# A change to a kernel

A Trainium2 kernel in Tile. Each change is traced through the code before it is run; then its result is given, and at the end why.

## The inputs

From the reference program:

~~~python
D_MODEL = 1024
BATCH = 1
SEQ = 2048
DEPTH = 1
CHUNK = 64
EPS = 1e-6
D_MLSTM = D_MODEL // 2
D_RGLRU = D_MODEL // 2
D_SSD = D_MODEL // 2
D_MIX = D_MLSTM + D_RGLRU + D_SSD
MLSTM_HEADS = 4
MLSTM_HEAD_DIM = D_MLSTM // MLSTM_HEADS
RGLRU_BLOCKS = 8
RGLRU_BLOCK_DIM = D_RGLRU // RGLRU_BLOCKS
RGLRU_C = 8.0
SSD_HEAD_DIM = 64
SSD_HEADS = D_SSD // SSD_HEAD_DIM
SSD_GROUPS = 2
SSD_STATE = 128
SSD_CONV_CH = D_SSD + 2 * SSD_GROUPS * SSD_STATE
CONV_WIDTH = 4
FFN_CONV_WIDTH = 3
D_FF = 2816
IN_SIZES = (D_MLSTM, D_MLSTM, MLSTM_HEADS, MLSTM_HEADS, D_RGLRU, D_RGLRU, D_SSD, SSD_CONV_CH, SSD_HEADS)
D_IN = D_MLSTM * 2 + MLSTM_HEADS * 2 + D_RGLRU * 2 + D_SSD + SSD_CONV_CH + SSD_HEADS
kernel_name = "hymba_mlstm_rglru_ssd_convffn_sandwich"
_first_inputs = setup_inputs
~~~

The reference program's inputs, by name, type and shape:

~~~text
x: float32 [1, 2048, 1024]
norm_mix_pre: float32 [1, 1024]
norm_mix_post: float32 [1, 1024]
norm_ffn_pre: float32 [1, 1024]
norm_ffn_post: float32 [1, 1024]
w_in: float32 [1, 1024, 3600]
conv_m_w: float32 [1, 4, 512]
conv_m_b: float32 [1, 512]
w_q_m: float32 [1, 4, 128, 128]
w_k_m: float32 [1, 4, 128, 128]
w_v_m: float32 [1, 4, 128, 128]
b_i_m: float32 [1, 4]
b_f_m: float32 [1, 4]
norm_m: float32 [1, 512]
conv_r_w: float32 [1, 4, 512]
conv_r_b: float32 [1, 512]
w_a_r: float32 [1, 8, 64, 64]
b_a_r: float32 [1, 512]
w_x_r: float32 [1, 8, 64, 64]
b_x_r: float32 [1, 512]
lam_r: float32 [1, 512]
conv_s_w: float32 [1, 4, 1024]
conv_s_b: float32 [1, 1024]
dt_bias_s: float32 [1, 8]
a_log_s: float32 [1, 8]
d_skip_s: float32 [1, 8]
norm_s: float32 [1, 512]
w_out: float32 [1, 1536, 1024]
w_up: float32 [1, 1024, 5632]
conv_f_w: float32 [1, 3, 5632]
conv_f_b: float32 [1, 5632]
w_down: float32 [1, 2816, 1024]
~~~

## The kernel

This version passes the check below. Parts that the changes do not touch are left out, as marked.

~~~python
import math
from contextlib import ExitStack
import concourse.bass as bass
import concourse.tile as tile
from concourse import mybir
from concourse.masks import make_identity
from concourse._compat import with_exitstack
F32 = mybir.dt.float32
F32R = mybir.dt.float32r
AF = mybir.ActivationFunctionType
ALU = mybir.AluOpType
P = 128
S = 2048
D = 1024
KT = D // P
TH = 1024
NHALF = S // TH
NCH = TH // P
DFF = 2816
NFF = DFF // P
# ... lines 21 to 29 left out
PRE_D, PRE_D_AT = [(i, j) for i in range(2) for j in range(11)], 20
PRE_B, PRE_U = 11, (8, 11, 14, 17)
# ... lines 32 to 37 left out
NA, ZX, W_AT, S_AT = 2, 5, 0, 1
# ... lines 39 to 41 left out
LAST_K = (3, 2, 4, 1, 0, 5, 9, 6, 8, 7, 11, 10)
# ... lines 43 to 54 left out
NPAR = _n
@with_exitstack
def tile_hymba_layer(ctx: ExitStack, tc: tile.TileContext, io, out, scr):
# ... lines 58 to 60 left out
    def c_tile(shape, name, dt=F32):
        return const.tile(shape, dt, name=name, tag=name)
# ... lines 63 to 65 left out
    def halves(n, k):
        return [c_tile([P, k, NCH], f"{n}{half}") for half in range(NHALF)]
    gt = halves("gt", 20)
    cs = halves("cs", 4)
# ... lines 70 to 79 left out
        nc.scalar.activation(junk, src, AF.Square, accum_out=ss)
        nc.scalar.activation(ss, ss, AF.Sqrt, scale=scale, bias=epst)
        nc.vector.reciprocal(ss, ss)
    def winograd_diffs(out, b11, b12, b21, b22):
        nc.vector.tensor_tensor(out[:, 0], b12, b11, op=ALU.subtract)
        nc.gpsimd.tensor_tensor(out[:, 2], b22, b12, op=ALU.subtract)
        nc.vector.tensor_tensor(out[:, 1], b22, out[:, 0], op=ALU.subtract)
        nc.vector.tensor_tensor(out[:, 3], out[:, 1], b21, op=ALU.subtract)
    def split3(pss, lhs, rhs, first, last):
        lh, ll = lhs
        rh, rl = rhs
        a = nc.tensor.matmul(pss, lh, rh, start=first, stop=False, skip_group_check=True)
        nc.tensor.matmul(pss, lh, rl, start=False, stop=False, skip_group_check=True)
        nc.tensor.matmul(pss, ll, rh, start=False, stop=last, skip_group_check=True)
        return a
    class Product:
        def __init__(self, hp, sp, rp, pu, src, nm, banks, raws=3, cs=4, cps=4):
# ... lines 97 to 103 left out
        def bank(self, nm):
            return self.pu.tile([P, 512], F32, name=nm, tag="pu", bufs=self.banks)
        def parts(self, pool, src, nm, tag, bufs, lo_eng):
            hi = pool.tile([P, 512], F32R, name=nm + "h", tag=tag, bufs=bufs)
            self.last = nc.scalar.activation(hi, src, AF.Copy).ins
            lo = pool.tile([P, 512], F32R, name=nm + "l", tag=tag, bufs=bufs)
            lo_eng.tensor_tensor(lo, src, hi.bitcast(F32), op=ALU.subtract)
            return hi, lo
        def sub(self, nm, a, b, op=ALU.subtract):
            t = self.rp.tile([P, 512], F32, name=nm, tag="T", bufs=self.raws + 2)
            nc.vector.tensor_tensor(t, a, b, op=op)
            return t
        def whole_block(self, name, pool, nm):
            hi, lo = (
                pool.tile([P, 4, 512], F32R, name=nm + name + q, tag="H" + name, bufs=2) for q in "hl"
# ... lines 119 to 122 left out
        def block(self, half, k, name, lo_eng, pool=None, raw=None):
            n = f"{self.nm}A{half}_{k}{name}"
            i, j = int(name[1]) - 1, int(name[2]) - 1
            rp, tag, bufs = raw or (self.rp, "T", self.raws + 2)
            r = rp.tile([P, 512], F32, name=n, tag=tag, bufs=bufs)
            t0 = half * TH + i * 512
# ... lines 129 to 134 left out
            hi, lo = self.H[k][name]
            nc.scalar.activation(hi, r, AF.Copy)
            lo_eng.tensor_tensor(lo, r, hi.bitcast(F32), op=ALU.subtract)
        def sums(self, half, k):
            n = f"{self.nm}S{half}_{k}"
            t0 = half * TH
# ... lines 141 to 144 left out
            a11, a12, a21, a22 = r1[:, 0:512], r2[:, 0:512], r1[:, 512:], r2[:, 512:]
            h = self.H[k]
            s1 = self.sub(n + "s1", a21, a22, ALU.add)
            h["s1"] = self.parts(self.sp("s1"), s1, n + "s1", "Hs1", 8, nc.gpsimd)
            s2 = self.sub(n + "s2", s1, a11)
            h["s2"] = self.parts(self.sp("s2"), s2, n + "s2", "Hs2", 8, nc.gpsimd)
            s4 = self.sub(n + "s4", a12, s2)
            h["s4"] = self.parts(self.sp("s4"), s4, n + "s4", "Hs4", 8, nc.vector)
            s3 = self.sub(n + "s3", a11, a21)
            h["s3"] = self.parts(self.sp("s3"), s3, n + "s3", "Hs3", 8, nc.gpsimd)
        def presum(self, half, k, pools, with_parts):
            (rp, rt, rb), (cp, ct, cb) = pools
            n = f"{self.nm}Q{half}_{k}"
            t0 = half * TH
            r = [rp.tile([P, 2, 512], F32, name=n + q, tag=rt, bufs=rb) for q in "ab"]
            for j in range(2):
                nc.sync.dma_start(r[j].rearrange("p a b -> p (a b)"), self.src[4 * j + k, :, t0 : t0 + TH])
            a11, a21, a12, a22 = r[0][:, 0], r[0][:, 1], r[1][:, 0], r[1][:, 1]
            if with_parts:
                for name, src in (("a11", a11), ("a12", a12), ("a22", a22)):
                    eng = nc.gpsimd if k % 2 else nc.vector
                    self.H[k][name] = self.parts(self.hp, src, n + name, "H" + name, 8, eng)
            c = cp.tile([P, 512], F32, name=n + "c", tag=ct, bufs=cb)
            nc.vector.tensor_tensor(c, a11, a21, op=ALU.subtract)
            nc.vector.tensor_tensor(a21, a21, a22, op=ALU.add)
            nc.vector.tensor_tensor(a11, a21, a11, op=ALU.subtract)
            nc.vector.tensor_tensor(a12, a12, a11, op=ALU.subtract)
            def store():
                for i, q in enumerate((a21, a11, c, a12)):
                    nc.sync.dma_start(self.summed[half, i, :, k], q)
            return store
        def summed_of(self, half, name):
            i = int(name[1]) - 1
            for q in range(2):
                r = self.rp.tile([P, 2, 512], F32, name=f"{self.nm}S{half}_{q}{name}r", tag="raw", bufs=self.raws)
                self.load = nc.sync.dma_start(r, self.summed[half, i, :, 2 * q : 2 * q + 2]).ins
                for j in range(2):
                    k = 2 * q + j
                    eng = nc.vector if k % 2 else nc.gpsimd
                    self.H[k][name] = self.parts(
                        self.sp(name), r[:, j], f"{self.nm}S{half}_{k}{name}", "H" + name, 8, eng
                    )
        def all_sums(self, half):
            t0 = half * TH
            pool = self.sp("s3")
            s3 = [None] * 4
            def entry(k, name, src, eng):
                self.H[k][name] = self.parts(self.sp(name), src, f"{self.nm}S{half}_{k}{name}", "H" + name, 8, eng)
            for k in (0, 1, 3, 2):
                n = f"{self.nm}S{half}_{k}"
                if k in (0, 3):
                    r = [self.rp.tile([P, 2, 512], F32, name=n + q, tag="raw", bufs=self.raws) for q in "ab"]
                    for j in range(2):
                        dst = r[j].rearrange("p a b -> p (a b)")
                        nc.sync.dma_start(dst, self.src[4 * j + k, :, t0 : t0 + TH])
                    (a11, a21), (a12, a22) = ((q[:, 0], q[:, 1]) for q in r)
                else:
                    a = []
                    for q in range(4):
                        t = pool.tile([P, 512], F32, name=f"{n}r{q}", tag="Hs3", bufs=8)
                        o = t0 + 512 * (q % 2)
                        nc.sync.dma_start(t, self.src[4 * (q // 2) + k, :, o : o + 512])
                        a.append(t)
                    a11, a21, a12, a22 = a
                nc.vector.tensor_tensor(a22, a21, a22, op=ALU.add)
                entry(k, "s1", a22, nc.gpsimd if k % 2 else nc.vector)
                if k in (0, 3):
                    nc.vector.tensor_tensor(a21, a11, a21, op=ALU.subtract)
                    s3[k] = a21
                else:
                    s3[k] = self.sub(n + "s3", a11, a21)
                nc.vector.tensor_tensor(a11, a22, a11, op=ALU.subtract)
                entry(k, "s2", a11, nc.gpsimd if k % 2 else nc.vector)
                nc.vector.tensor_tensor(a12, a12, a11, op=ALU.subtract)
                entry(k, "s4", a12, nc.vector)
                yield
# ... lines 221 to 227 stand in the diff
            nc.sync.dma_start(rb, w_ap[:, 2:4, :])
            b11, b21, b22, b12 = ra[:, 0], ra[:, 1], rb[:, 0], rb[:, 1]
            w = {}
            def ent(n, src):
                eng = nc.vector if n in on_dve else nc.gpsimd
                if self.wp1 is not None and n in (("T1", "T2") if sums_first else ("b11", "b21")):
                    w[n] = self.parts(self.wp1, src, nm + n, "w1", 4, eng)
                else:
                    w[n] = self.parts(tp, src, nm + n, "w", self.ws, eng)
# ... lines 237 to 251 stand in the diff
                ent("T4", T4)
                ent("b21", b21)
            return w
        def last_unit(self, tp, w, nm, after):
            ca = tp.tile([P, TH], F32, name=nm + "ca", tag="c", bufs=self.cs)
            cb = tp.tile([P, TH], F32, name=nm + "cb", tag="c", bufs=self.cs)
            def product(wn, hn):
                pss = self.bank(nm + hn)
                for k in range(4):
                    sl = slice(k * P, (k + 1) * P)
                    split3(pss, (w[wn][0][:, sl], w[wn][1][:, sl]), self.H[k][hn], k == 0, k == 3)
                return pss
            def t(n):
                return (self.kp or tp).tile([P, 512], F32, name=nm + n, tag="cp", bufs=4)
            def step(dst, a, b, op=ALU.add):
                with tc.high_priority(offset=EVAC):
                    nc.vector.tensor_tensor(dst, a, b, op=op)
                return dst
            P1 = product("b11", "a11")
            p1 = t("p1")
            with tc.high_priority(offset=EVAC):
                nc.scalar.activation(p1, P1, AF.Copy)
            P2 = product("b21", "a12")
            step(ca[:, 0:512], P2, p1)
            P6 = product("T2", "s2")
            u2 = step(p1, P6, p1)
            P7 = product("T3", "s3")
            u3 = step(t("u3"), P7, u2)
            P4 = product("T4", "a22")
            step(ca[:, 512:], u3, P4, ALU.subtract)
            after(0, ca, cb)
            P5 = product("T1", "s1")
            step(cb[:, 512:], P5, u3)
            step(u2, P5, u2)
            after(1, ca, cb)
            P3 = product("b22", "s4")
            step(cb[:, 0:512], P3, u2)
            after(2, ca, cb)
            return ca, cb
        def unit(self, tp, w, nm, after=None, sums_first=False):
            H = self.H
            def product(pss, wn, hn, first):
                for k in range(4):
                    sl = slice(k * P, (k + 1) * P)
                    split3(pss, (w[wn][0][:, sl], w[wn][1][:, sl]), H[k][hn], first and k == 0, k == 3)
                done.append(hn)
            def keep(src, n2):
                c_ = (self.kp or tp).tile([P, 512], F32, name=nm + n2, tag="cp", bufs=self.cps)
                nc.scalar.activation(c_, src, AF.Copy)
                return c_
            done = []
            def step():
                if after is not None:
                    after(done[-1])
            ca = tp.tile([P, TH], F32, name=nm + "ca", tag="c", bufs=self.cs)
            cb = tp.tile([P, TH], F32, name=nm + "cb", tag="c", bufs=self.cs)
            if sums_first:
                Z, X, W, U, Y, V = (self.bank(nm + n) for n in "ZXWUYV")
# ... lines 310 to 321 left out
                with tc.high_priority(offset=EVAC):
                    p1 = keep(Y, "p1")
                u2 = (self.kp or tp).tile([P, 512], F32, name=nm + "u2", tag="cp", bufs=self.cps)
# ... lines 325 to 338 left out
            X, Y, Z, V = (self.bank(nm + n) for n in "XYZV")
            product(X, "b11", "a11", True)
            with tc.high_priority(offset=EVAC):
                p1 = keep(X, "p1")
# ... lines 343 to 350 left out
            with tc.high_priority(offset=EVAC):
                p5 = keep(Z, "p5")
            step()
            product(X, "T2", "s2", False)
            with tc.high_priority(offset=EVAC):
                u2 = keep(X, "u2")
# ... lines 357 to 362 left out
            with tc.high_priority(offset=EVAC):
                u3 = keep(X, "u3")
# ... lines 365 to 368 left out
    def conv(tp, c_, taps, bias, tail, half, nm, bufs=4):
        n = len(taps)
        u = tp.tile([P, TH], F32, name=nm, tag="c", bufs=bufs)
        nc.scalar.activation(u, c_, AF.Identity, scale=taps[n - 1], bias=bias)
        for sh in range(1, n):
            w_ = taps[n - 1 - sh]
            nc.vector.scalar_tensor_tensor(
                u[:, sh:], c_[:, 0 : TH - sh], w_, u[:, sh:], op0=ALU.mult, op1=ALU.add
            )
            if half > 0:
                nc.vector.scalar_tensor_tensor(
                    u[:, 0:sh], tail[:, n - 1 - sh :], w_, u[:, 0:sh], op0=ALU.mult, op1=ALU.add
                )
        if half < NHALF - 1:
            nc.vector.tensor_copy(tail, c_[:, TH - (n - 1) : TH])
        return u
    late = []
    def store_late(dst, src, eng=nc.sync):
# ... lines 387 to 396 left out
            return rg.tile([P, *dims], F32, name=nm, tag="cp", bufs=cps)
# ... lines 398 to 452 left out
        nc.scalar.activation(e, ax, AF.Exp, scale=-1.0)
# ... lines 454 to 471 left out
    def load_wo(k, raw=None):
        hp, np_ = wo_pool[:2]
        par = prep_pool[2]
        pool, tag, bufs = raw or ((np_, "nraw", 1) if k < 4 else (wo_pool[2], "raw", 2))
        src = pool.tile([P, D], F32, name=f"wor{k}", tag=tag, bufs=bufs)
# ... lines 477 to 490 left out
    def phase_i():
        c1 = ExitStack()
        ip = c1.enter_context(tc.tile_pool(name="ip", bufs=1))
        hx = ExitStack()
        hp = hx.enter_context(tc.tile_pool(name="hp", bufs=1, reuse_waits="tile", side="right"))
# ... lines 496 to 498 left out
        rp = cx.enter_context(tc.tile_pool(name="rp", bufs=1))
        px_ = ExitStack()
        pu = px_.enter_context(tc.tile_pool(name="pu", bufs=1, space=PSUM))
# ... lines 502 to 511 left out
        par = ip.tile([P, NPAR], F32, name="par", tag="par")
# ... lines 513 to 518 left out
        tails = ip.tile([P, 16, 3], F32, name="tails", tag="tails")
        prod = Product(hp, lambda n: sp, rp, pu, scr["hT"], "i", 6)
        prod.whole, prod.ws = True, 18
        def norm_tile(pool, tt, xt, bufs, blocks=None):
# ... lines 523 to 540 left out
            def store():
                nc.sync.dma_start(scr["hT"][:, :, tt * P : (tt + 1) * P].rearrange("k p t -> p k t"), hT)
# ... lines 543 to 550 left out
            def bank(n):
                return ps.tile([P, 512], F32, name=f"{n}{half}", tag=ptag, bufs=2 if ptag == "px" else 1)
# ... lines 553 to 626 left out
        def t_units(half, tp, tu, between=None, tail=None, w=None):
# ... lines 628 to 681 left out
            def weights(ci):
                src = io["win_n0"] if ci == 0 else io["win_n"][ci - 1]
                ncol = src.shape[2]
                w = []
                for kh in range(2):
                    nm = f"n{half}_{ci}{kh}"
                    hi, lo = place(nm + "h", ncol), place(nm + "l", ncol)
                    early = ci == chunks[0] or chunks[0] == half == 0
                    for q in range(2 if early else 1):
                        ks = slice(2 * q, 2 * q + 2) if early else slice(0, 4)
                        if early:
                            raw = rp.tile([P, 2, ncol], F32, name=f"{nm}r{q}", tag="raw", bufs=prod.raws)
                        else:
                            raw = pools[-1].tile([P, 4, ncol], F32, name=nm + "r", tag="nraw", bufs=rbufs)
                        nc.sync.dma_start(raw, src[:, kh * 4 + ks.start : kh * 4 + ks.stop])
                        nc.scalar.activation(hi[:, ks], raw, AF.Copy)
                        (nc.vector if half == 0 or early else nc.gpsimd).tensor_tensor(
                            lo[:, ks], raw, hi[:, ks].bitcast(F32), op=ALU.subtract
                        )
                    w.append((hi, lo))
                return w, ncol
# ... lines 703 to 738 left out
        def open_pool(ctx_, nm, side="left"):
            return ctx_.enter_context(tc.tile_pool(name=nm, bufs=1, reuse_waits="tile", side=side))
# ... lines 741 to 849 left out
    def prep(tt, ps, tag, bufs=2):
        bp, ident, _ = prep_pool
        def short(nm, dt=F32):
            return bp.tile([P, 4, P], dt, name=f"{nm}{tt}", tag="cp", bufs=CPS)
# ... lines 854 to 868 left out
        nc.scalar.activation(r, r, AF.Sqrt, scale=1.0 / P, bias=epst)
# ... lines 870 to 893 left out
    def out_weights():
        wo_pool.append(wo_ctx.enter_context(tc.tile_pool(name="wp", bufs=1, reuse_waits="tile", side="right")))
# ... lines 896 to 898 left out
    def phase_m(c1, hx, rest, psum, gates):
        mp = c1.enter_context(tc.tile_pool(name="mp", bufs=1, reuse_waits="tile"))
        cp = c1.enter_context(tc.tile_pool(name="mc", bufs=1, reuse_waits="tile"))
# ... lines 902 to 910 left out
            def tile(self, shape, dt, name, tag, bufs):
                if tag == "rw":
                    return bpp.tile(shape, dt, name=name, tag="c", bufs=4)
                if tag in ("r10", "r11", "mt"):
                    return bpp.tile(shape, dt, name=name, tag="cp", bufs=CPS)
                n = math.prod(shape[1:])
                v = self.big[0 : shape[0], self.used : self.used + n]
                self.used += n
                assert self.used <= D
                return v.rearrange("p (a b) -> p a b", a=shape[1]) if len(shape) == 3 else v
        ps = c1.enter_context(tc.tile_pool(name="pm", bufs=1, space=PSUM, reuse_waits="tile"))
        psum.append(ps)
        def bank(nm, tag, bufs=1):
            return ps.tile([P, 512], F32, name=nm, tag=tag, bufs=bufs)
        def t2(nm, shape, tag, bufs):
            return mp.tile(list(shape), F32, name=nm, tag=tag, bufs=bufs)
        def keep(nm, shape):
            return cp.tile(list(shape), F32, name=nm, tag=nm)
# ... lines 929 to 935 left out
        par = keep("mpar", [P, NPAR])
# ... lines 937 to 986 left out
        def mlstm_pre(h, g, loaded, st):
# ... lines 988 to 1000 left out
            W = t2(nm + "W", [P, 2], "Wk", 3)
# ... lines 1002 to 1202 left out
        first = []
# ... lines 1204 to 1213 left out
        def add(gen, n, p0, p1, then=None):
# ... lines 1215 to 1231 left out
    first = phase_i()
    NJ = NFF // 2
    NU = 8
    dram = ctx.enter_context(tc.tile_pool(name="dram", bufs=1, space=bass.MemoryType.DRAM))
    aS = dram.tile([NU, P, NJ, 7, P], F32, name="aS", tag="aS")
    W = {}
# ... lines 1238 to 1267 left out
    def phase_b(up_prod, first):
        ctx2 = ExitStack()
        bp = ctx2.enter_context(tc.tile_pool(name="bp", bufs=1, reuse_waits="tile"))
# ... lines 1271 to 1280 left out
        def mix(tt, y):
            pm = [up_prod.bank(f"mix{tt}_{n}") for n in range(2)]
            order = [(n, k) for n in range(2) for k in range(12)]
            if tt == 0:
                order = [(n, k) for k in range(12) for n in range(2)]
            if tt == NT - 1:
                order = [(n, k) for k in LAST_K for n in range(2)]
# ... lines 1288 to 1292 left out
        def post(tt, pm):
# ... lines 1294 to 1296 left out
            s2 = uh.tile([P, 1], F32, name=f"bs{tt}b", tag="bs", bufs=4)
# ... lines 1298 to 1325 left out
            nc.sync.dma_start(scr["h2T"][:, :, ts_].rearrange("k p t -> p k t"), hT)
        nxt = first
        NT = S // P
        posts = []
        pm = store = None
        for tt in range(NT):
            cur = nxt
# ... lines 1333 to 1337 left out
            rest = mix(tt, cur)
            prev, pm = pm, next(rest)
            if tt + 1 < NT:
                nxt = next(coming)
                for _ in rest:
                    pass
            if tt >= 1:
                posts.append(post(tt - 1, prev))
                next(posts[-1])
                next(posts[-1])
            for _ in rest:
                pass
            if store is not None:
                store()
                store = None
            if PRE_B <= tt < PRE_B + 4:
                store = up_prod.presum(0, tt - PRE_B, ((bp, "uraw", 2), (bp, "us", 1)), True)
        ctx2.close()
        wo_ctx.close()
        return posts[-1], post(NT - 1, pm)
    def phase_u(prod, post_14, post_15):
        c1 = ExitStack()
        up = c1.enter_context(tc.tile_pool(name="up", bufs=1, reuse_waits="tile"))
        us = {
            n: c1.enter_context(tc.tile_pool(name="u" + n, bufs=1, reuse_waits="tile"))
            for n in ("s3", "s4", "s2", "s1")
        }
        uw = c1.enter_context(tc.tile_pool(name="uw", bufs=1, reuse_waits="tile"))
        rp = c1.enter_context(tc.tile_pool(name="urp", bufs=1, reuse_waits="tile"))
        par = up.tile([P, 176], F32, name="upar", tag="upar")
        nc.sync.dma_start(par, io["par"][:, COLS["cfw"][0] : COLS["cfw"][0] + 176])
        ftail = up.tile([P, 2 * NFF, 2], F32, name="ftail", tag="ftail")
        prod.sp, prod.rp, prod.kp = us.get, rp, up
        def next_half(n):
            if n[0] == "s":
                prod.summed_of(1, n)
            else:
                for k in range(4):
                    prod.block(1, k, n, nc.gpsimd if k % 2 else nc.vector)
        w = prod.weights(uw, io["wup_u"][0], "uw0_0", False, ("b21", "b22"))
        prod.summed_of(0, "s1")
        with tc.issue_after(prod.last):
            next(post_15)
        with tc.issue_after(prod.load):
            next(post_14, None)
        for n in ("s2", "s4", "s3"):
            prod.summed_of(0, n)
        def finish_b(n):
            if n == "s1":
                next(post_15)
            elif n == "s3":
                with tc.issue_after(prod.load):
                    next(post_15, None)
        def down_head():
            uh = prod.hp
            for j in range(NHEAD):
                r, t = (rp.tile([P, 4, 256], F32, name=f"d{n}{j}", tag="raw", bufs=prod.raws) for n in "rT")
                nc.sync.dma_start(r[:, 0:3], io["wdn"][0, j, :, 0:3])
                nc.sync.dma_start(t, scr["diffs"][0, j])
                wh, wl = (
                    [
                        uh.tile([P, 2, 256], F32R, name=f"d{n}{j}_{i}", tag=("Ha11", "Ha12")[j], bufs=8)
                        for i in range(4)
                    ]
                    for n in "hl"
                )
                for i, src in enumerate((r[:, 0:2], r[:, 2:3], t[:, 0:2], t[:, 2:4])):
                    n = src.shape[1]
                    nc.scalar.activation(wh[i][:, 0:n], src, AF.Copy)
                    nc.gpsimd.tensor_tensor(
                        wl[i][:, 0:n], src, wh[i][:, 0:n].bitcast(F32), op=ALU.subtract
                    )
                W[0, j] = [[w_[i // 2 if i < 3 else (i + 1) // 2][:, i % 2 if i < 3 else (i + 1) % 2] for i in range(7)]
                           for w_ in (wh, wl)]
                for u in range(2):
                    a = rp.tile([P, 7, P], F32, name=f"da{u}_{j}", tag="raw", bufs=prod.raws)
                    nc.sync.dma_start(a, aS[u, :, j])
                    n = ("s2", "s3")[u]
                    (h0, l0), (h1, l1) = (
                        [us[n].tile([P, 4, P], F32R, name=f"d{q}{u}_{j}_{i}", tag="H" + n, bufs=8) for q in "hl"]
                        for i in range(2)
                    )
                    nc.scalar.activation(h0[:, 0:3], a[:, 0:3], AF.Copy)
                    nc.gpsimd.tensor_tensor(l0[:, 0:3], a[:, 0:3], h0[:, 0:3].bitcast(F32), op=ALU.subtract)
                    nc.scalar.activation(h1, a[:, 3:7], AF.Copy)
                    nc.vector.tensor_tensor(l1, a[:, 3:7], h1.bitcast(F32), op=ALU.subtract)
                    A[0, u, j] = blocks_of(h0, 3) + blocks_of(h1, 4), blocks_of(l0, 3) + blocks_of(l1, 4)
        kept = {}
        def store_a(half, j, us_, slots, src, eng):
            dst = aS[4 * half + us_.start : 4 * half + us_.stop, :, j, slots, :]
            eng.dma_start(dst.rearrange("u p i t -> p u (i t)"), src)
        def operand(half, b, ug, h=slice(0, 4), eng=nc.sync):
            j = b % NJ
            n = h.stop - h.start
            v = ug.rearrange("p (u i t) -> p u i t", u=4, i=2)[:, h]
            if b < NJ:
                kept[j] = ug
                store_a(half, j, h, slice(0, 1), v[:, :, 0], eng)
                return None
            w = kept[j].rearrange("p (u i t) -> p u i t", u=4, i=2)[:, h]
            store_a(half, j, h, slice(1, 3), v.rearrange("p u i t -> p u (i t)"), eng)
            a11, a21, a12, a22 = w[:, :, 0], w[:, :, 1], v[:, :, 0], v[:, :, 1]
            c = rp.tile([P, n, P], F32, name=f"us{half}_{j}_{h.start}", tag="T", bufs=prod.raws + 2)
            nc.vector.tensor_tensor(c, a11, a21, op=ALU.subtract)
            nc.vector.tensor_tensor(a21, a21, a22, op=ALU.add)
            nc.vector.tensor_tensor(a11, a21, a11, op=ALU.subtract)
            nc.vector.tensor_tensor(a12, a12, a11, op=ALU.subtract)
            def store():
                for i, q in enumerate((a21, a11, c, a12)):
                    store_a(half, j, h, slice(3 + i, 4 + i), q, eng)
            return store
        def last(cur, nm, half, b):
            u = [prod.hp.tile([P, TH], F32, name=f"{nm}v{blk}", tag="c", bufs=prod.cs) for blk in (b, NFF + b)]
            def conv_part(c_, i, h):
                blk = (b, NFF + b)[i]
                w_ = [par[:, 3 * blk + k : 3 * blk + k + 1] for k in range(3)]
                hs = slice(h * 512, (h + 1) * 512)
                nc.scalar.activation(
                    u[i][:, hs], c_[:, hs], AF.Identity, scale=w_[2], bias=par[:, 132 + blk : 133 + blk]
                )
                for sh in (1, 2):
                    end = TH if h else 512
                    nc.vector.scalar_tensor_tensor(
                        u[i][:, h * 512 + sh : end], c_[:, h * 512 : end - sh], w_[2 - sh],
                        u[i][:, h * 512 + sh : end], op0=ALU.mult, op1=ALU.add,
                    )
                    if h == 0:
                        nc.vector.scalar_tensor_tensor(
                            u[i][:, 0:sh], ftail[:, blk, 2 - sh :], w_[2 - sh], u[i][:, 0:sh],
                            op0=ALU.mult, op1=ALU.add,
                        )
                        nc.vector.scalar_tensor_tensor(
                            u[i][:, 512 : 512 + sh], c_[:, 512 - sh : 512], w_[2 - sh], u[i][:, 512 : 512 + sh],
                            op0=ALU.mult, op1=ALU.add,
                        )
            def gate(h):
                hs = slice(h * 512, (h + 1) * 512)
                nc.vector.tensor_tensor(u[0][:, hs], u[0][:, hs], u[1][:, hs], op=ALU.mult)
                operand(half, b, u[0], slice(2 * h, 2 * h + 2), nc.gpsimd)()
            def after(n, ca, cb):
                if n == 0:
                    down_head()
                    conv_part(ca, 0, 1)
                    conv_part(ca, 0, 0)
                    nc.scalar.activation(u[0], u[0], AF.Gelu_apprx_tanh)
                elif n == 1:
                    conv_part(cb, 1, 1)
                else:
                    conv_part(cb, 1, 0)
                    gate(0)
                    gate(1)
            prod.last_unit(prod.hp, cur, nm, after)
            for j in range(NHEAD):
                for u in range(2):
                    products(0, u, (j,))
        def prediffs(ps_, j):
            r, t = (
                rp.tile([P, 4, 256], F32, name=f"p{ps_}_{j}{n}", tag="raw", bufs=prod.raws) for n in "rT"
            )
            nc.sync.dma_start(r, io["wdn"][ps_, j])
# ... lines 1498 to 1540 stand in the diff
        up_prod = Product(uh, None, None, pu, scr["h2T"], "u", 8, 4, 7)
        up_prod.summed = scr["summed"]
        phase_u(up_prod, *phase_b(up_prod, first))
    def phase_d():
        ctx2 = ExitStack()
        pools = {
            tag: ctx2.enter_context(tc.tile_pool(name="d" + tag, bufs=1, reuse_waits="tile"))
            for tag in ("W2", "W1", "gf", "y", "p1", "ss", "ssd_", "a", "k4", "A", "W0")
        }
        def tile_(shape, name, tag, bufs=1, dt=F32):
            return pools[tag].tile(shape, dt, name=name, tag=tag, bufs=bufs)
        AHEAD = 3
        raw = {}
        fin = {}
        def w_tiles(nm, j):
            tag, n = ("W0", 2) if j in (2, 3) else ("W1", NJ - 4) if j < NJ - 2 else ("W2", 2)
            return [tile_([P, 7, 256], nm + p, tag, 2 * n, F32R) for p in "hl"]
        def weights(ps_, j):
            nm = f"d{ps_}_{j}"
            wr = tile_([P, 4, 256], nm + "r", "k4", 4)
            T = tile_([P, 4, 256], nm + "T", "k4", 4)
            if (ps_, j) in PRE_D:
                nc.sync.dma_start(wr[:, 0:3], io["wdn"][ps_, j, :, 0:3])
                nc.sync.dma_start(T, scr["diffs"][ps_, j])
            else:
                nc.sync.dma_start(wr, io["wdn"][ps_, j])
                winograd_diffs(T, wr[:, 0], wr[:, 3], wr[:, 1], wr[:, 2])
            wh, wl = w_tiles(nm, j)
            nc.scalar.activation(wh[:, 0:3], wr[:, 0:3], AF.Copy)
            nc.gpsimd.tensor_tensor(wl[:, 0:3], wr[:, 0:3], wh[:, 0:3].bitcast(F32), op=ALU.subtract)
            nc.scalar.activation(wh[:, 3:7], T, AF.Copy)
            nc.vector.tensor_tensor(wl[:, 3:7], T, wh[:, 3:7].bitcast(F32), op=ALU.subtract)
            W[ps_, j] = blocks_of(wh), blocks_of(wl)
        def load(ps_, u, j):
            a = tile_([P, 7, P], f"e{ps_}_{u}_{j}a", "a", 3)
            nc.sync.dma_start(a, aS[u, :, j])
            raw[ps_, u, j] = a
        def tokens(ps_, u, j):
            cn = f"e{ps_}_{u}_{j}"
            a = raw.pop((ps_, u, j))
            ah = tile_([P, 7, P], cn + "h", "A", 8, dt=F32R)
            al = tile_([P, 7, P], cn + "l", "A", 8, dt=F32R)
            nc.scalar.activation(ah, a, AF.Copy)
            nc.vector.tensor_tensor(al, a, ah.bitcast(F32), op=ALU.subtract)
            A[ps_, u, j] = blocks_of(ah), blocks_of(al)
        def prefetch(u):
            us = slice(2 * u * P, 2 * (u + 1) * P)
# ... lines 1588 to 1624 left out
        def finish(ps_, u, banks):
            un = f"e{ps_}_{u}"
            R1, R2, R6, R5, R3, R7, R4 = [banks[i // 2][:, i % 2] for i in range(7)]
            p1 = tile_([P, 256], un + "p1", "p1")
# ... lines 1629 to 1690 left out
        def prepare(i):
            if i < len(seq) and seq[i] in place:
                n = place[seq[i]]
                if n + 1 < len(todo):
                    load(*todo[n + 1])
                ps_, u, j = todo[n]
                if ps_ == 0 and u == 0:
                    weights(0, j)
                if ps_ == 0 and u == 1 and j in W_AGAIN:
                    weights(0, W_AGAIN.index(j))
                tokens(ps_, u, j)
# ... lines 1702 to 1707 left out
        for i, (ps_, u, j) in enumerate(seq):
# ... lines 1709 to 1723 left out
        for st in pending:
# ... lines 1725 to 1738 left out
    par = np.concatenate(
        [
            cols(g["norm_mix_pre"]), cols(g["norm_ffn_pre"]),
            taps(g["conv_m_w"]), cols(g["conv_m_b"]),
            taps(g["conv_r_w"]), cols(g["conv_r_b"]), cols(g["b_a_r"]), cols(g["b_x_r"]), cols(g["lam_r"]),
            taps(g["conv_s_w"]), cols(g["conv_s_b"]),
# ... lines 1745 to 1768 left out
    wup_u = pairs(g["w_up"][0].reshape(D, 2, NFF, P).transpose(0, 2, 1, 3))
    wdn = g["w_down"][0].reshape(2, NFF // 2, P, 2, 2, 256).transpose(3, 1, 2, 4, 0, 5)
    wdn = wdn.reshape(2, NFF // 2, P, 4, 256)[:, :, :, [0, 1, 3, 2], :]
# ... lines 1772 to 1792 left out
def _program(arrays):
# ... lines 1794 to 1796 left out
    io = {
        k: nc.dram_tensor(f"in_{k}_dram", a.shape, mybir.dt.from_np(a.dtype), kind="ExternalInput").ap()
        for k, a in arrays.items()
    }
    out = nc.dram_tensor("out_0_dram", (S, D), F32, kind="ExternalOutput").ap()
    with _tile.TileContext(nc) as tc:
        with tc.tile_pool(name="scr", bufs=1, space=bass.MemoryType.DRAM) as dp:
# ... lines 1804 to 1807 left out
                "gate": dp.tile([S, D], F32, name="gate", tag="gate"),
                "yn": dp.tile([S, D], F32, name="yns", tag="yns"),
                "yrT": dp.tile([4, P, S], F32, name="yrT", tag="yrT"),
                "summed": dp.tile([NHALF, 4, P, 4, 512], F32, name="summed", tag="summed"),
                "diffs": dp.tile([2, NFF // 2, P, 4, 256], F32, name="diffs", tag="diffs"),
# ... lines 1813 to 1826 left out
~~~

## The check

Each version is built for the chip and then run in the instruction-level simulator with its race detector on. The run must end, and the outputs must be finite and agree with the reference within bounds. A version can fail by a data race, a semaphore race, a deadlock, NaN or inf, wrong values, a read of memory that it has not written, or a refusal by the build. The simulator fills memory that was never written with NaN and refuses most reads of bytes that still belong to an earlier tile. Tile gives a tile its slot at its first write; tiles of one tag take their slots in the order in which the code first writes them, while other ready work may be reordered; a deadlock over slots is found when the kernel is built. The race detector takes semaphore waits and drains, with what follows from them, as order. Queue order serves between TensorE's matmuls and transposes, except in the row-tile case below; on another engine it does not order a compute instruction's write after an earlier compute instruction's read, whatever the distance. It also counts as data races, when nothing orders them, two engines on one PSUM bank and 32-partition quadrant, reads included; two matmuls from different row tiles of one tiling mode into one bank and quadrant; and two Pool instructions in which different Q7 cores both read or both write the same 16 partitions, the cores being counted from each operand's start partition. A wait on an engine's compute instruction covers its earlier compute instructions. Most reads of SBUF or PSUM bytes last written under another tensor's name are refused, padding included.

## Change 1, to the kernel above

~~~diff
--- before.py
+++ after.py
@@ -221,7 +221,7 @@
             for k in (0, 1, 3, 2):
                 entry(k, "s3", s3[k], nc.vector if k % 2 else nc.gpsimd)
             yield
-        def weights(self, tp, w_ap, nm, sums_first=False, on_dve=()):
+        def weights(self, tp, w_ap, nm, sums_first=False, on_dve=(), diffs=None):
             ra = self.rp.tile([P, 2, 512], F32, name=nm + "ra", tag="raw", bufs=self.raws)
             nc.sync.dma_start(ra, w_ap[:, 0:2, :])
             rb = self.rp.tile([P, 2, 512], F32, name=nm + "rb", tag="raw", bufs=self.raws)
@@ -237,15 +237,22 @@
             if not sums_first:
                 ent("b11", b11)
                 ent("b21", b21)
-            T1 = self.sub(nm + "T1", b12, b11)
-            T2 = self.sub(nm + "T2", b22, T1)
-            T4 = self.sub(nm + "T4", T2, b21)
+            def loaded(i):
+                t = self.rp.tile([P, 512], F32, name=f"{nm}T{i + 1}", tag="T", bufs=self.raws + 2)
+                nc.sync.dma_start(t, diffs[:, i])
+                return t
+            if diffs is not None:
+                T1, T2, T4 = (loaded(i) for i in (0, 1, 3))
+            else:
+                T1 = self.sub(nm + "T1", b12, b11)
+                T2 = self.sub(nm + "T2", b22, T1)
+                T4 = self.sub(nm + "T4", T2, b21)
             if not sums_first:
                 ent("T4", T4)
             ent("T1", T1)
             ent("T2", T2)
             ent("b22", b22)
-            T3 = self.sub(nm + "T3", b22, b12)
+            T3 = self.sub(nm + "T3", b22, b12) if diffs is None else loaded(2)
             ent("T3", T3)
             if sums_first:
                 ent("b11", b11)
@@ -1498,43 +1505,265 @@
             winograd_diffs(t, r[:, 0], r[:, 3], r[:, 1], r[:, 2])
             return lambda: nc.sync.dma_start(scr["diffs"][ps_, j], t)
         order = [b for j in range(NJ) for b in (j, NJ + j)]
-        store = sums_ = None
-        for half in range(NHALF):
-            for at, b in enumerate(order):
-                nm = f"u{half}_{b}"
-                for st in (store, sums_):
-                    if st is not None:
-                        st()
-                store = sums_ = None
-                if PRE_D_AT <= half * NFF + at < PRE_D_AT + len(PRE_D):
-                    store = prediffs(*PRE_D[half * NFF + at - PRE_D_AT])
-                if half == 0 and at in PRE_U:
-                    store = prod.presum(1, PRE_U.index(at), ((rp, "raw", prod.raws), (rp, "T", prod.raws + 2)), False)
-                after = next_half if half == 0 and b == NFF - 1 else finish_b if half + b == 0 else None
-                res = []
-                sums_first = half == (b < NFF - 1) and b in (0, NFF - 1)
-                nxt = half * NFF + at + 1
-                cur = w
-                if nxt < NHALF * NFF:
-                    h2, b2 = nxt // NFF, order[nxt % NFF]
-                    w = prod.weights(
-                        uw, io["wup_u"][b2], f"uw{h2}_{b2}", h2 == (b2 < NFF - 1) and b2 in (0, NFF - 1),
-                        ("T4",) if h2 == (b2 < NFF - 1) and b2 in (0, NFF - 1) else (),
+        N = NHALF * NFF
+        wT = dram.tile([NFF, P, 4, 512], F32, name="wT", tag="wT")
+        W_ = {0: w}
+        def where(n):
+            half, at = divmod(n, NFF)
+            return half, at, order[at], f"u{half}_{order[at]}"
+        def sums_first(n):
+            return n in (NFF - 1, NFF)
+        def prepare(n):
+            half, _, b, _ = where(n)
+            first = sums_first(n)
+            W_[n] = prod.weights(
+                uw, io["wup_u"][b], f"uw{half}_{b}", first, ("T4",) if first else (), wT[b] if half else None
+            )
+        def conv_taps(half, u, c, blk, sh):
+            w_ = par[:, 3 * blk + 2 - sh : 3 * blk + 3 - sh]
+            if half:
+                nc.vector.scalar_tensor_tensor(u, c[:, 2 - sh : 2 - sh + TH], w_, u, op0=ALU.mult, op1=ALU.add)
+            else:
+                nc.vector.scalar_tensor_tensor(
+                    u[:, sh:], c[:, 2 : 2 + TH - sh], w_, u[:, sh:], op0=ALU.mult, op1=ALU.add
+                )
+        def c_tile(nm):
+            return prod.hp.tile([P, TH + 2], F32, name=nm, tag="c", bufs=prod.cs)
+        def unit_events(n, at):
+            half, pos, b, nm = where(n)
+            t0, t1 = 28 * n, 28 * (n + 1)
+            st = {}
+            dve, act = nc.vector.tensor_tensor, nc.scalar.activation
+            def step(bk, wn, hn, first, k):
+                if first and k == 0:
+                    st[bk] = prod.bank(nm + bk)
+                sl = slice(k * P, (k + 1) * P)
+                w = W_[n][wn]
+                split3(st[bk], (w[0][:, sl], w[1][:, sl]), prod.H[k][hn], first and k == 0, k == 3)
+            for q, (bk, wn, hn, first) in enumerate((
+                ("X", "b11", "a11", True), ("Y", "b21", "a12", True), ("V", "T4", "a22", True),
+                ("Z", "T1", "s1", True), ("X", "T2", "s2", False), ("Z", "b22", "s4", False),
+                ("X", "T3", "s3", False),
+            )):
+                for k in range(4):
+                    at(t0 + 4 * q + k, step, bk, wn, hn, first, k)
+            def keep(name, bk):
+                st[name] = prod.kp.tile([P, 512], F32, name=nm + name, tag="cp", bufs=prod.cps)
+                act(st[name], st[bk], AF.Copy)
+            def c_of(i):
+                name, blk = ("ca", "cb")[i], (b, NFF + b)[i]
+                st[name] = c_tile(nm + name)
+                if half:
+                    act(st[name][:, 0:2], ftail[:, blk, :], AF.Copy)
+            def evac(name, h, x, y, op=ALU.add):
+                dve(st[name][:, 2 + 512 * h : 514 + 512 * h], st[x], st[y], op=op)
+            at(t0 + 4, keep, "p1", "X")
+            at(t0 + 9.4, c_of, 0)
+            at(t0 + 9.5, evac, "ca", 0, "Y", "p1")
+            at(t0 + 16, keep, "p5", "Z")
+            at(t0 + 20, keep, "u2", "X")
+            at(t0 + 24.1, c_of, 1)
+            at(t0 + 24.2, evac, "cb", 0, "Z", "u2")
+            at(t1, keep, "u3", "X")
+            at(t1, evac, "cb", 1, "X", "p5")
+            at(t1 + 0.8, evac, "ca", 1, "u3", "V", ALU.subtract)
+            def conv0(i):
+                name, blk = ("ca", "cb")[i], (b, NFF + b)[i]
+                st["u", i] = prod.hp.tile([P, TH], F32, name=f"{nm}v{blk}", tag="c", bufs=prod.cs)
+                act(
+                    st["u", i], st[name][:, 2:], AF.Identity, scale=par[:, 3 * blk + 2 : 3 * blk + 3],
+                    bias=par[:, 132 + blk : 133 + blk],
+                )
+            def tap(i, sh):
+                conv_taps(half, st["u", i], st[("ca", "cb")[i]], (b, NFF + b)[i], sh)
+            def tails():
+                for i in range(2):
+                    act(ftail[:, (b, NFF + b)[i], :], st[("ca", "cb")[i]][:, TH:], AF.Copy)
+            def gelu():
+                act(st["u", 0], st["u", 0], AF.Gelu_apprx_tanh)
+            def gate():
+                dve(st["u", 0], st["u", 0], st["u", 1], op=ALU.mult)
+            at(t1 + 1.0, conv0, 1)
+            at(t1 + 2.8, conv0, 0)
+            if half == 0:
+                at(t1 + 4.6, tails)
+            at(t1 + 4.4, tap, 1, 1)
+            at(t1 + 6.3, tap, 1, 2)
+            at(t1 + 8.3, tap, 0, 1)
+            at(t1 + 10.2, tap, 0, 2)
+            at(t1 + 13, gelu)
+            at(t1 + 15.2, gate)
+            for t, f in operand_steps(half, b, st):
+                at(t1 + t, f)
+        def operand_steps(half, b, st):
+            j = b % NJ
+            h = slice(0, 4)
+            def view(u):
+                return u.rearrange("p (u i t) -> p u i t", u=4, i=2)
+            def keep():
+                kept[j] = st["u", 0]
+                store_a(half, j, h, slice(0, 1), view(kept[j])[:, :, 0], nc.sync)
+            def blocks():
+                w, v = view(kept[j]), view(st["u", 0])
+                return w[:, :, 0], w[:, :, 1], v[:, :, 0], v[:, :, 1]
+            def store_blocks():
+                store_a(half, j, h, slice(1, 3), view(st["u", 0]).rearrange("p u i t -> p u (i t)"), nc.sync)
+            def s3():
+                a11, a21, _, _ = blocks()
+                st["c"] = rp.tile([P, 4, P], F32, name=f"us{half}_{j}", tag="T", bufs=prod.raws + 2)
+                nc.vector.tensor_tensor(st["c"], a11, a21, op=ALU.subtract)
+            def s1():
+                _, a21, _, a22 = blocks()
+                nc.vector.tensor_tensor(a21, a21, a22, op=ALU.add)
+            def s2():
+                a11, a21, _, _ = blocks()
+                nc.vector.tensor_tensor(a11, a21, a11, op=ALU.subtract)
+            def s4():
+                a11, _, a12, _ = blocks()
+                nc.vector.tensor_tensor(a12, a12, a11, op=ALU.subtract)
+            def store_sums():
+                a11, a21, a12, _ = blocks()
+                for i, q in enumerate((a21, a11, st["c"], a12)):
+                    store_a(half, j, h, slice(3 + i, 4 + i), q, nc.sync)
+            if b < NJ:
+                return [(17, keep)]
+            return [(17, store_blocks), (17.2, s3), (18.2, s1), (19.2, s2), (22, s4), (25, store_sums)]
+        def weight_events(n, at):
+            half, pos, b, _ = where(n)
+            nm = f"uw{half}_{b}"
+            t0 = 28 * (n - 1)
+            w = W_[n] = {}
+            st = {}
+            def load():
+                for name, ks in (("ra", slice(0, 2)), ("rb", slice(2, 4))):
+                    st[name] = rp.tile([P, 2, 512], F32, name=nm + name, tag="raw", bufs=prod.raws)
+                    nc.sync.dma_start(st[name], io["wup_u"][b, :, ks])
+                st.update(b11=st["ra"][:, 0], b21=st["ra"][:, 1], b22=st["rb"][:, 0], b12=st["rb"][:, 1])
+            def load_t():
+                for i in (3, 0, 1, 2):
+                    t = rp.tile([P, 512], F32, name=f"{nm}T{i + 1}", tag="T", bufs=prod.raws + 2)
+                    nc.sync.dma_start(t, wT[b, :, i])
+                    st[f"T{i + 1}"] = t
+            def diff(name, x, y):
+                st[name] = prod.sub(nm + name, st[x], st[y])
+            def store_t(*which):
+                for i in which:
+                    nc.sync.dma_start(wT[b, :, i - 1], st[f"T{i}"])
+            def hi(name):
+                w[name] = [
+                    uw.tile([P, 512], F32R, name=nm + name + q, tag="w", bufs=prod.ws) for q in "hl"
+                ]
+                nc.scalar.activation(w[name][0], st[name], AF.Copy)
+            def lo(name, eng):
+                eng.tensor_tensor(w[name][1], st[name], w[name][0].bitcast(F32), op=ALU.subtract)
+            at(t0 - 28 + (9 if aux(n - 3) else 2), load)
+            early = 5 if sums_first(n) else 0
+            if half:
+                at(t0 - 28 + 21, load_t)
+            else:
+                at(t0 + 1.7 - early, diff, "T1", "b12", "b11")
+                at(t0 + 2.4 - early, diff, "T2", "b22", "T1")
+                at(t0 + 3.1 - early, diff, "T4", "T2", "b21")
+                at(t0 + 12.2 - 2 * early, diff, "T3", "b22", "b12")
+                at(t0 + 5.1, store_t, 1, 2, 4)
+                at(t0 + 13.1, store_t, 3)
+            names = ("T1", "T2", "b22", "T3", "b11", "T4", "b21") if early else (
+                "b11", "b21", "T4", "T1", "T2", "b22", "T3"
+            )
+            for i, (name, th, tl) in enumerate(zip(
+                names, (-1, 2.5, 5, 7, 11, 15, 19), (0, 4.0, 6.2, 8.2, 12.1, 16.5, 20.2)
+            )):
+                at(t0 + th, hi, name)
+                at(t0 + tl, lo, name, nc.vector if i else nc.gpsimd)
+        def aux(n):
+            half, at = divmod(n, NFF)
+            if half == 0 and at in PRE_U:
+                return "sums", PRE_U.index(at)
+            if 0 <= n - PRE_D_AT < len(PRE_D):
+                return "diffs", PRE_D[n - PRE_D_AT]
+            return None
+        def aux_events(n, at):
+            t0 = 28 * n
+            kind, q = aux(n)
+            nm = f"x{n}"
+            st = {}
+            def raw(name):
+                st[name] = rp.tile([P, 4, 256], F32, name=nm + name, tag="raw", bufs=prod.raws)
+                return st[name]
+            if kind == "diffs":
+                ps_, j = q
+                def load():
+                    nc.sync.dma_start(raw("r"), io["wdn"][ps_, j])
+                def make():
+                    r, t = st["r"], raw("t")
+                    winograd_diffs(t, r[:, 0], r[:, 3], r[:, 1], r[:, 2])
+                def store():
+                    nc.sync.dma_start(scr["diffs"][ps_, j], st["t"])
+            else:
+                k = q
+                def halves(t):
+                    t = t.rearrange("p a b -> p (a b)")
+                    return t[:, 0:512], t[:, 512:]
+                def load():
+                    for j, name in enumerate("rt"):
+                        nc.sync.dma_start(
+                            raw(name).rearrange("p a b -> p (a b)"), prod.src[4 * j + k, :, TH : 2 * TH]
+                        )
+                def make():
+                    (a11, a21), (a12, a22) = halves(st["r"]), halves(st["t"])
+                    c = st["c"] = rp.tile([P, 512], F32, name=nm + "c", tag="T", bufs=prod.raws + 2)
+                    nc.vector.tensor_tensor(c, a11, a21, op=ALU.subtract)
+                    nc.vector.tensor_tensor(a21, a21, a22, op=ALU.add)
+                    nc.vector.tensor_tensor(a11, a21, a11, op=ALU.subtract)
+                    nc.vector.tensor_tensor(a12, a12, a11, op=ALU.subtract)
+                def store():
+                    (a11, a21), (a12, a22) = halves(st["r"]), halves(st["t"])
+                    for i, x in enumerate((a21, a11, st["c"], a12)):
+                        nc.sync.dma_start(prod.summed[1, i, :, k], x)
+            at(t0 + 17.5, load)
+            at(t0 + 26, make)
+            at(t0 + 28 + 3, store)
+        def steady(first, end):
+            ev = []
+            def at(t, f, *args):
+                ev.append((t, len(ev), f, args))
+            for n in range(first, end):
+                unit_events(n, at)
+                if aux(n) and n < end - 1:
+                    aux_events(n, at)
+            for n in range(first + 1, end + 1):
+                weight_events(n, at)
+            with tc.manual_schedule():
+                for _, _, f, args in sorted(ev, key=lambda e: e[:2]):
+                    f(*args)
+        def single(n, after):
+            half, at, b, nm = where(n)
+            store = None
+            if aux(n):
+                store = prediffs(*aux(n)[1]) if aux(n)[0] == "diffs" else None
+            if n + 1 not in W_:
+                prepare(n + 1)
+            res = []
+            for c_, blk in zip(prod.unit(prod.hp, W_[n], nm, after, sums_first(n)), (b, NFF + b)):
+                res.append(
+                    conv(
+                        prod.hp, c_, [par[:, 3 * blk + k : 3 * blk + k + 1] for k in range(3)],
+                        par[:, 132 + blk : 133 + blk], ftail[:, blk, :], half, f"{nm}v{blk}", prod.cs,
                     )
-                if nxt == NHALF * NFF:
-                    last(cur, nm, half, b)
-                    continue
-                for c_, blk in zip(prod.unit(prod.hp, cur, nm, after, sums_first), (b, NFF + b)):
-                    res.append(
-                        conv(
-                            prod.hp, c_, [par[:, 3 * blk + k : 3 * blk + k + 1] for k in range(3)],
-                            par[:, 132 + blk : 133 + blk], ftail[:, blk, :], half, f"{nm}v{blk}", prod.cs,
-                        )
-                    )
-                ug, uv = res
-                nc.scalar.activation(ug, ug, AF.Gelu_apprx_tanh)
-                nc.vector.tensor_tensor(ug, ug, uv, op=ALU.mult)
-                sums_ = operand(half, b, ug, eng=nc.gpsimd if half and at == NFF - 2 else nc.sync)
+                )
+            ug, uv = res
+            nc.scalar.activation(ug, ug, AF.Gelu_apprx_tanh)
+            nc.vector.tensor_tensor(ug, ug, uv, op=ALU.mult)
+            sums_ = operand(half, b, ug)
+            for st in (store, sums_):
+                if st is not None:
+                    st()
+        single(0, finish_b)
+        steady(1, NFF - 1)
+        single(NFF - 1, next_half)
+        single(NFF, None)
+        steady(NFF + 1, N - 1)
+        last(W_[N - 1], where(N - 1)[3], 1, where(N - 1)[2])
         c1.close()
     pu = ctx.enter_context(tc.tile_pool(name="puu", bufs=1, space=PSUM, reuse_waits="tile"))
     with tc.tile_pool(name="uh", bufs=1, reuse_waits="tile") as uh:
~~~

### Trace

1. Hunks, in order.
- `weights` gains `diffs=None`. It touches tag "T" (`raws + 2` = 6 slots) and takes DMAs into T tiles.
- The middle hunk adds `loaded(i)`, which reads `diffs[:, i]`. T1, T2, T4 and T3 then come from DRAM rather than from `self.sub`.
- The last hunk replaces the loop over `half` and `at`. New there are the DRAM tile `wT` of [22, 128, 4, 512], the dict `W_`, and, among other functions, `prepare`, `unit_events`, `weight_events`, `aux`, `aux_events`, `steady` and `single`. It touches tags "raw" (4), "T" (6), "c" (cs = 7, slot now TH + 2 columns), "cp" (4), "w" (`ws`) and "pu" (8 banks), plus `ftail`, `aS`, `scr["diffs"]` and `prod.summed`.

2. Call order. NFF = 22, NJ = 11, N = 44 and `order` = 0, 11, 1, 12, ..., 10, 21. The calls are `single(0)`, `steady(1, 21)`, `single(21)`, `single(22)`, `steady(23, 43)`, `last` for 43. Units 1..20 and 23..42 run in the steady parts, so all 44 are covered once. Weights: 0 comes from `W_ = {0: w}`, 1 from `prepare(1)`, 2..21 from `weight_events` (`range(first + 1, end + 1)`), 22 from `single(21)`, 23 from `single(22)`, 24..43 from the second steady part. Each `W_[n]` exists before its unit, so that bookkeeping closes.

3. Winograd arithmetic. X holds b11·a11 and is kept as p1 at t0+4. It adds T2·s2 at steps 16..19 and is kept as u2 at 20, then adds T3·s3 at 24..27 and is kept as u3 at t1. Z holds T1·s1, is kept as p5 at 16, and adds b22·s4 at 20..23. `cb` half 0 is Z + u2, `cb` half 1 is X + p5, and `ca` half 1 is u3 - V. `last_unit` builds the same sums, so the formulas agree.

4. PSUM banks. One unit opens X, Y, V and Z. The next unit opens X at t1 while the old X, V and Z may still be read; that is at most 8 with `banks` = 8. In event order the last reads of the old banks stand at t1 + 0.8, before the next Y at t1 + 4. No slot is needed before its release is issued.

5. Tag "c". Does anything hold 7 slots past need? With unit n even, its u0 is kept from 30.8 to 81 (relative to 28n, the partner's `store_sums` at 56 + 25). The odd unit's ca spans 37.4–66.2, cb 52.1–62.3, u1 57–71.2, u0 58.8–81. The next ca starts at 65.4. The greatest count is 5, below 7.

6. Tag "cp": p1 4–9.5, p5 16–28, u2 20–24.2, u3 28–28.8, so at most 2 at once against 4 slots.

7. Tag "raw". For weight n with t0 = 28(n-1), ra lives from -26 to 4 and rb from -26 to 16.5. The next pair loads at +2, making 4. With an aux at unit n-1, a "sums" aux takes both r and t at 17.5 and they last to 31, while a "diffs" aux has r from 17.5 to 26 and t from 26 to 31; by 17.5 rb has gone; the following load moves to +9 because of `9 if aux(n - 3) else 2`. Four slots suffice.

8. Tag "T", half 0: aux c from -2 to 3, T1 1.7–8.2, T2 2.4–12.1, T4 3.1–6.2, T3 12.2–20.2, operand c 17.2–25. At most 4 together. Half 1: four tiles from -7 beside operand c (to -3), 5 of 6. Tag "w" depends on `ws`, whose default is in left-out lines; no claim is made on it.

9. Convolution edges. In half 0 the taps read `c[:, 2 : 2 + TH - sh]`, so columns 0 and 1, unwritten in that half, are not read. In half 1 `act(st[name][:, 0:2], ftail[:, blk, :], AF.Copy)` writes them first. `tails` copies `[:, TH:]`, the last two tokens, into `ftail`; units 0 and 21 use `conv`, which copies the same two. All 44 tails are written before half 1 reads them.

10. Who writes `wT` before it is read? The only writing line is `nc.sync.dma_start(wT[b, :, i - 1], st[f"T{i}"])` in `store_t`, scheduled by `weight_events` where `half` is 0. That runs for n = 2..21, whose b values are 1, 12, 2, 13, ..., 10, 21. Blocks 0 (n = 0) and 11 (n = 1) are absent.
   - n = 0 was made by `prod.weights(uw, io["wup_u"][0], "uw0_0", False, ("b21", "b22"))`, and n = 1 by `prepare(1)`. The body of `weights`, visible in print and diff together, makes T1..T4 by `self.sub` and stores none.

11. Is block 0 read? `single(21)` finds 22 absent from `W_` and calls `prepare(22)`: half = 1, b = order[0] = 0, so `diffs` is `wT[0]`. `loaded` then runs `nc.sync.dma_start(t, diffs[:, i])` for i = 0, 1, 3 and 2. All of `wT[0]` is unwritten. `prepare(23)` in `single(22)` reads `wT[11]` likewise. Could another path have filled them? `wT` is a new DRAM tile written only in `store_t`, so no. The suspicion stands: no schedule writes these bytes.

12. Consequence. For blocks 24..43, b = 1..10 and 12..21 are all written, so only these two blocks are affected. Those DMAs bring never-written bytes into T tiles, which are split to hi and lo and enter the matmuls of units 22 and 23. Any such bytes would be NaN.

13. The diffs of the down weights. `aux(20)` gives ("diffs", (0, 0)) since `PRE_D_AT` is 20. `steady(1, 21)` issues it only under `n < end - 1`, that is 20 < 20, which is false. `single` handles 21 and 22 only, and 23..41 pass 42. So `scr["diffs"][0, 0]` is never stored here, yet `down_head` issues `nc.sync.dma_start(t, scr["diffs"][0, j])` at j = 0 if NHEAD exceeds 0, and `phase_d` would read any block in `PRE_D` otherwise. A second unwritten read, later than the first.

14. PRE_U: at = 8, 11, 14 and 17 are all below 20, so every `summed[1]` block is stored before `next_half` loads it in `single(21)`. Four blocks, four stores; this closes.

15. Weighing. The `wT[0]` read is certain on every schedule and comes before the `wT[11]` and `diffs[0, 0]` reads. Nothing printed shows an earlier deadlock or race; `ws` and the order inside the manual schedule are the unseen remainder. The forecast is a read of memory never written, at `loaded` for unit 22. Its NaN would reach the outputs if the load itself were let through, which makes E the nearest alternative.

Verdict before the run: it reads memory that it has not written, or goes out of bounds (chance of passing: 3 in 100).

### Result

The version produced NaN or inf.

~~~text
NonfiniteError: wT_12479 has 65536 nan elements, 100%
~~~

## Trying a fix

Steps 10 and 11 found it: `wT_12479` is `wT`, and 65536 is 128 x 512, one wholly unwritten `diffs[:, i]`. `weights` must store the differences of blocks 0 and 11, which keeps later loads. Step 13's missing `diffs[0, 0]` is mended too.

~~~diff
--- before.py
+++ after.py
@@ -222,5 +222,5 @@
                 entry(k, "s3", s3[k], nc.vector if k % 2 else nc.gpsimd)
             yield
-        def weights(self, tp, w_ap, nm, sums_first=False, on_dve=(), diffs=None):
+        def weights(self, tp, w_ap, nm, sums_first=False, on_dve=(), diffs=None, save=None):
             ra = self.rp.tile([P, 2, 512], F32, name=nm + "ra", tag="raw", bufs=self.raws)
             nc.sync.dma_start(ra, w_ap[:, 0:2, :])
@@ -254,4 +254,7 @@
             ent("b22", b22)
             T3 = self.sub(nm + "T3", b22, b12) if diffs is None else loaded(2)
+            if save is not None:
+                for i, t in enumerate((T1, T2, T3, T4)):
+                    nc.sync.dma_start(save[:, i], t)
             ent("T3", T3)
             if sums_first:
@@ -1382,5 +1385,6 @@
                 for k in range(4):
                     prod.block(1, k, n, nc.gpsimd if k % 2 else nc.vector)
-        w = prod.weights(uw, io["wup_u"][0], "uw0_0", False, ("b21", "b22"))
+        wT = dram.tile([NFF, P, 4, 512], F32, name="wT", tag="wT")
+        w = prod.weights(uw, io["wup_u"][0], "uw0_0", False, ("b21", "b22"), None, wT[0])
         prod.summed_of(0, "s1")
         with tc.issue_after(prod.last):
@@ -1507,5 +1511,4 @@
         order = [b for j in range(NJ) for b in (j, NJ + j)]
         N = NHALF * NFF
-        wT = dram.tile([NFF, P, 4, 512], F32, name="wT", tag="wT")
         W_ = {0: w}
         def where(n):
@@ -1518,5 +1521,6 @@
             first = sums_first(n)
             W_[n] = prod.weights(
-                uw, io["wup_u"][b], f"uw{half}_{b}", first, ("T4",) if first else (), wT[b] if half else None
+                uw, io["wup_u"][b], f"uw{half}_{b}", first, ("T4",) if first else (),
+                wT[b] if half else None, None if half else wT[b],
             )
         def conv_taps(half, u, c, blk, sh):
@@ -1730,5 +1734,5 @@
             for n in range(first, end):
                 unit_events(n, at)
-                if aux(n) and n < end - 1:
+                if aux(n):
                     aux_events(n, at)
             for n in range(first + 1, end + 1):
~~~

All 22 blocks of `wT` are now stored in half 0 before any is loaded, and `aux_events(20)` stores `diffs[0, 0]`. The new reads hold four "T" tiles of 6 a little longer. At unit 20 two "raw" tiles join `ra` and `rb` of unit 21, which makes 4 of 4. A race or wrong value after unit 22, hidden until now, is the chief risk. Chance of passing: 73 in 100.

The patched version passed the check.

The pass bears out the cause for `wT`. The `aux` hunk was not tested alone, and the patched version was not run on a chip. The patch cures the fault; it gives up no reuse and adds eight stores to `wT`, and the `aux` hunk adds one load, the differences and one store for `diffs[0, 0]`. "4 of 4" is false by event times: `rb` is last used at 566.2 and `ra` at 580.2, while r comes at 577.5 and t at 586, so at most 2 are live.

## Why change 1 failed

The rule comes from the check and the code: float32 bytes that a DMA loads from a DRAM tile must be written before they are read, and the simulator fills memory that was never written with NaN. Before the change nothing could miss: `weights` computed T1 to T4 by `self.sub` in both halves.

The second fault falls under the same rule. The old loop called `prediffs` at every position of `PRE_D`, while `n < end - 1` dropped position 20.

A chip would be harmed (not run): units 22 and 23 would multiply by whatever DRAM held instead of the differences of `w_up`.

The trace in hindsight. The forecast named the real cause but not the kind of failure: it said a read of unwritten memory, and the result is NaN or inf. Steps 10 and 11 decided the case and hold. Step 15 chose wrongly between the two kinds: it put NaN second and looked for it at the outputs, while the run reported it under the name of `wT` itself. Step 8 left `ws` open, and step 13 left open, through the unprinted NHEAD, whether `down_head` or `phase_d` makes the second read. The failing result shows that the build found no slot deadlock and that the run got as far as a `wT` load. Steps 7 and 8 give weight 21 the spans of the other weights, which is false: `sums_first(21)` is true, so its names come in another order, its `ra` lasts to 20.2 and its `rb` to 6.2, and its differences are made earlier. Their slot counts still hold.

To carry over. When a change caches a computed value in a tile and reads it in a later pass, list the indices that each producer writes, the peeled first trips included, against those the later pass reads. Test loop-end conditions such as `n < end - 1` the same way.
